# A change to a kernel

A Trainium2 kernel in raw Bass. Each change is traced through the code before it is run; then its result is given, and at the end why.

## The inputs

From the reference program:

~~~python
D_MODEL = 1024
BATCH = 1
SEQ = 256
DEPTH = 2
MIX_WIDTH = D_MODEL
A_HEADS = 8
A_HEAD_DIM = 64
IDX_HEADS = 8
IDX_DIM = 64
TOPK_MAX = 256
Q_BLOCK = 128
B_HEADS = 4
B_KEY_DIM = 64
B_VAL_DIM = 128
GATE_RANK = 16
GATE_TAU = 16.0
CHUNK = 64
D_FF = 2816
N_EXPERTS = 8
TOP_K_EXPERTS = 2
MOE_BLOCK = 256
N_DENSE = (DEPTH + 1) // 2
N_MOE = DEPTH // 2
DN_ALPHA = (2 * DEPTH) ** 0.25
DN_BETA = (8 * DEPTH) ** -0.25
NORM_EPS = 1e-5
A_Q_W = A_HEADS * A_HEAD_DIM
A_K_W = A_HEAD_DIM
A_V_W = A_HEAD_DIM
I_Q_W = IDX_HEADS * IDX_DIM
I_K_W = IDX_DIM
I_W_W = IDX_HEADS
B_Q_W = B_HEADS * B_KEY_DIM
B_K_W = B_HEADS * B_KEY_DIM
B_V_W = B_HEADS * B_VAL_DIM
B_G_W = B_HEADS * B_VAL_DIM
B_A_W = GATE_RANK
SEG_WIDTHS = (A_Q_W, A_K_W, A_V_W, I_Q_W, I_K_W, I_W_W, B_Q_W, B_K_W, B_V_W, B_G_W, B_A_W)
VALUE_SEGS = (2, 8)
PROJ_WIDTH = A_Q_W + A_K_W + A_V_W + I_Q_W + I_K_W + I_W_W + B_Q_W + B_K_W + B_V_W + B_G_W + B_A_W
kernel_name = 'hybrid_dsa_gla_deepnorm_moe'
def setup_inputs(seed: int = 0) -> dict:
    key = jax.random.key(seed)
    ks = jax.random.split(key, 20)
    f32 = jnp.float32
    nrm = lambda k, shape: jax.random.normal(k, shape, f32)
    col_scale = jnp.concatenate([
        jnp.full((w,), DN_BETA if i in VALUE_SEGS else 1.0, f32) for i, w in enumerate(SEG_WIDTHS)])
    return {
        'x': nrm(ks[0], (BATCH, SEQ, D_MODEL)),
        'c': nrm(ks[1], (BATCH, D_MODEL)),
        'w_in': nrm(ks[2], (DEPTH, D_MODEL, PROJ_WIDTH)) * (D_MODEL ** -0.5) * col_scale,
        'w_a2': nrm(ks[3], (DEPTH, GATE_RANK, B_HEADS * B_KEY_DIM)) * (GATE_RANK ** -0.5),
        'b_a': 0.1 * nrm(ks[4], (DEPTH, B_HEADS * B_KEY_DIM)),
        'gla_norm_g': 1.0 + 0.1 * nrm(ks[5], (DEPTH, B_VAL_DIM)),
        'w_out': nrm(ks[6], (DEPTH, MIX_WIDTH, D_MODEL)) * (MIX_WIDTH ** -0.5) * DN_BETA,
        'w_mod': nrm(ks[7], (DEPTH, D_MODEL, 6 * D_MODEL)) * (D_MODEL ** -0.5) * 0.1,
        'b_mod': 0.01 * nrm(ks[8], (DEPTH, 6 * D_MODEL)),
        'ln_g': 1.0 + 0.1 * nrm(ks[9], (DEPTH, 2, D_MODEL)),
        'ln_b': 0.02 * nrm(ks[10], (DEPTH, 2, D_MODEL)),
        'ffn_w_gate': nrm(ks[11], (N_DENSE, D_MODEL, D_FF)) * (D_MODEL ** -0.5),
        'ffn_w_up': nrm(ks[12], (N_DENSE, D_MODEL, D_FF)) * (D_MODEL ** -0.5),
        'ffn_w_down': nrm(ks[13], (N_DENSE, D_FF, D_MODEL)) * (D_FF ** -0.5) * DN_BETA,
        'w_router': nrm(ks[14], (N_MOE, D_MODEL, N_EXPERTS)) * (D_MODEL ** -0.5),
        'b_router': 0.01 * nrm(ks[15], (N_MOE, N_EXPERTS)),
        'moe_w_gate': nrm(ks[16], (N_MOE, N_EXPERTS, D_MODEL, D_FF)) * (D_MODEL ** -0.5),
        'moe_w_up': nrm(ks[17], (N_MOE, N_EXPERTS, D_MODEL, D_FF)) * (D_MODEL ** -0.5),
        'moe_w_down': nrm(ks[18], (N_MOE, N_EXPERTS, D_FF, D_MODEL)) * (D_FF ** -0.5) * DN_BETA,
    }
def setup_inputs(seed=0):
    import zlib
    import numpy as np
    out = dict(_drawn_inputs(seed))
    spreads = {}
    factors = {'b_a': 4.067, 'b_mod': 2.701, 'b_router': 21.744}
    for name, (base, spread) in spreads.items():
        noise = np.random.default_rng([zlib.crc32(name.encode()), seed]).standard_normal(out[name].shape)
        drawn = base * np.exp(spread * noise) if base else spread * noise
        out[name] = __import__('jax').numpy.asarray(drawn.astype(out[name].dtype))
    for name, factor in factors.items():
        out[name] = (out[name] * factor).astype(out[name].dtype)
    return out
~~~

## The kernel

This version passes the check below. Parts that the changes do not touch are left out, as marked.

~~~python
from contextlib import ExitStack
import concourse.bass as bass
from concourse import mybir
F32 = mybir.dt.float32
F32R = mybir.dt.float32r
I32 = mybir.dt.int32
ALU = mybir.AluOpType
ACT = mybir.ActivationFunctionType
AX = mybir.AxisListType
P = 128
D = 1024
KT = D // P
T = 256
TT = T // P
DEPTH = 2
# ... lines 16 to 28 left out
WMAX = 1024
NRAW = 14
# ... lines 31 to 34 left out
PER_EXPERT, FIRST = 35, 8
PER_PAIR = 2 * PER_EXPERT
# ... lines 37 to 50 left out
              (BV, 256), (BV + 256, 256), (BG, 256), (BG + 256, 256)]
NIN = len(W_IN_UNITS)
W_OUT_ORDER = (0, 2, 1, 3)
NU = NIN + len(W_OUT_ORDER)
# ... lines 55 to 61 stand in the diff
ROWS_DENSE, ROWS_MIX1 = 24, 64
ROWS_AT_STEP = (0, 5, 5, 5, 5, 4, 4, 4, 4, 4, 0)
MOD_AT_STEP = {3: 5, 5: 6, 6: 7, 8: 8}
FIRST_ROWS = [(1, k) for k in range(4)] + [(a, k + 4 * a) for k in range(4) for a in (1, 0)] + [(0, k) for k in range(4, 8)]
X_AFTER = (9, 11)
HF0, HF1, YC0, YC1, X0 = range(5)
NROWBUF = X0 + 8
# ... lines 69 to 75 stand in the diff
YT_BANK, YT_PAIR = (6, 7, 0, 3), (2, 3, 0, 1)
HEAD_GROUPS = [(0, range(p, 8, 2), 128) for p in range(2)] + [(1, range(g + p, g + p + 4, 2), 256) for g in (0, 4) for p in range(2)]
NG = len(HEAD_GROUPS)
def hybrid_decoder(nc, x, c, w_in, w_a2, b_a, gla_norm_g, w_out, w_mod, b_mod, ln_g, ln_b,
# ... lines 80 to 82 left out
    with ctx:
        top = [16640]
        def place(name, shape, dt=F32, at=None):
            size = 4
            for n in shape[1:]:
                size *= n
            size = (size + 31) // 32 * 32
            if at is None:
                at = top[0]
                top[0] += size
            return nc.alloc_sbuf_tensor_at(name, shape, dt, offset=at)
        def sem(name):
            return ctx.enter_context(nc.semaphore(name))
        x_sb = place("x_sb", [P, TT, D])
# ... lines 97 to 103 left out
        ycat = place("ycat", [P, TT, D])
        rows_at = top[0]
        g_row = place("g_row", [P, D])
        lng_row = place("lng_row", [P, D])
        lnb_row = place("lnb_row", [P, D])
        hidT_at = top[0]
# ... lines 110 to 127 left out
        modT = place("modT", [P, DEPTH * 48])
        ln_mod = place("ln_mod", [P, 3, 2, KT], at=stage_at)
        c_act = place("c_act", [P, KT])
# ... lines 131 to 151 left out
        over = top[0]
# ... lines 153 to 199 left out
        pT1 = place("pT1", [P, 16, P], at=hfull_at)
# ... lines 201 to 212 left out
        mod_first = place("mod_first", [P, KT, 2 * D], at=over)
        top[0] = spare_at
        mod_acc = [place(f"mod_acc{i}", [P, D]) for i in range(2)]
        assert top[0] <= 229344, top[0]
        mod_row = [[place(f"mod_row{l}_{i}", [P, D], at=at) for i, at in enumerate(
            [hfull_at, hfull_at + 4096, ycat_at, ycat_at + 4096] + [over + (32 if l else 48) * 1024 + 4096 * j for j in range(4 if l else 8)]
            + [over + 56 * 1024, over + 60 * 1024, over + 64 * 1024] * l)]
            for l in range(DEPTH)]
        u_at = [over - 48 * 1024, over - 40 * 1024, over - 8 * 1024, hidT_at]
        uh_at = [over - 32 * 1024, over - 24 * 1024, over - 16 * 1024]
        u_raw = [place(f"u_raw{i}", [P, KT, UNITC], at=at) for i, at in enumerate(u_at)]
        u_low = [place(f"u_low{i}", [P, KT, UNITC], F32R, at=at) for i, at in enumerate(u_at)]
        u_high = [place(f"u_high{i}", [P, KT, UNITC], F32R, at=at) for i, at in enumerate(uh_at)]
        raw_at = [over + 8192 * i for i in (0, 1, 2, 3, 6, 7, 8, 9, -6, -5, -4, -3, -2, -1)]
        assert over + 80 * 1024 <= end
        raw_w = [place(f"raw_w{i}", [P, 2, WMAX], at=raw_at[i]) for i in range(NRAW)]
        one_P = place("one_P", [P, TT, 2, SLOTS], F32R, at=over + 40 * 1024)
        heT = [place(f"heT{i}", [P, GROUPS, 8, 32], at=hidT_at + 3072 * i) for i in range(2)]
        he = place("he", [P, GROUPS, 256], at=hidT_at + 8192)
        xg = place("xg", [P, 2, KT, SLOTS], at=hTH_at)
        y_sum = place("y_sum", [P, D], at=hTL_at)
        last_G = place("last_G", [P, TT, GROUPS, P], at=hTL_at)
# ... lines 235 to 240 stand in the diff
        xL0 = place("xL0", [P, D], F32R, at=over + 36 * 1024)
        xL1 = place("xL1", [P, D], F32R, at=hfull_at + 4096)
        xH, xL = [xH0, xH1], [xL0, xL1]
        XB, XB_ORDER = ((4, 5), (6, 3)), ((0, 0), (1, 0), (1, 1), (0, 1))
        yH = place("yH", [P, D], F32R, at=hfull_at)
        yL = place("yL", [P, D], F32R, at=spare_at + 4096)
        gate3_row = mod_acc[0]
        bank = [ctx.enter_context(nc.psum_tensor(f"bank{i}", [P, 512], F32)) for i in range(8)]
        s = {}
        for name in """const c_ld x_ld stage_ld stage2_ld small_ld rows_ld wa2_ld pads stageT cols_rd cact mod_sum ik row_rd mod_ps modT x_ln xT_ps hfull hT_H hT_L
            brow_ld gn_ld wH wL proj evac idx_ps relu idxacc dve_chain act_chain pool_chain z_ps az decay
            qe ke kx_e kfac_rd gla_in hfull_a lnm wo at_ps at_sb at_msk o_ps ssq rms lg_ps lg_sb nmax pexp pt_ps pt_sb pv_ps ycat
# ... lines 253 to 265 stand in the diff
            return range(n, n + ROWS_AT_STEP[q])
        def row_landed(n):
            return 16 + 16 * sum(ROW_BUF[i] == ROW_BUF[n] for i in range(n + 1))
        def row_before(n):
# ... lines 270 to 291 left out
        def landed(first, g, ends):
            total = 0
            for i in range(first, g + 1, NRAW):
                n = i - FIRST
                q = n % PER_EXPERT
                down = DOWN_AT[0] <= q < GU_AT[2] or DOWN_AT[1] <= q < GU_AT[3] or q >= (DOWN_AT[2] if not ends or n < PER_EXPERT else GU_AT[3])
                total += 16 if n >= 0 and down else 32
            return total
        def slot_landed(pr, n, ends):
            g = FIRST + n
            return pr * landed(g, g + PER_PAIR - NRAW, False) + landed(g % NRAW, g, ends)
        @block.sync
        def _(sp):
            for i, (a, k) in enumerate(FIRST_ROWS):
                sp.dma_start(mod_first[:, k, a * D:(a + 1) * D], w_mod[0, k * P:(k + 1) * P, a * D:(a + 1) * D]).then_inc(mod_ld[i], 16)
# ... lines 307 to 311 left out
            def load_mod_rows(*rows):
                for n in rows:
                    m, l, a, k = MOD_ROWS[n]
                    mix = int(n >= ROWS_MIX1)
                    before = row_before(n)
                    if before is not None:
                        sp.wait_ge(s["row_rd"], before + 1)
                    if n == 0:
# ... lines 320 to 333 stand in the diff
                        sp.wait_ge(s["x_ln"], 2)
                    if n == ROWS_MIX1:
                        sp.wait_ge(s["x_ln"], 4)
                    sp.dma_start(mod_row[mix][ROW_BUF[n]][:], w_mod[l, k * P:(k + 1) * P, a * D:(a + 1) * D])\
                        .then_inc(row_ld[ROW_BUF[n]], 16)
            def unit_load(l, u):
                if u >= 4:
                    sp.wait_ge(s["proj"], l * NU + u - 3)
                elif l:
                    if u < 2:
                        sp.wait_ge(s["f_guL"], 2 * (STEPS - 2))
                    elif u == 2:
                        sp.wait_ge(s["f_gu"], 2 * (STEPS - 1))
                    else:
                        sp.wait_ge(s["f_d"], 4 * STEPS)
                for src, at in unit_parts(l, u):
# ... lines 350 to 356 stand in the diff
                    load_mod_rows(*rows_after_unit[l].get(u, ()))
            mixer_loads(0)
            def dense_gu(q):
                if q == 0:
                    sp.wait_ge(s["yT_L"], 4)
                elif q == 1:
                    sp.wait_ge(s["proj"], NU)
                elif q == 2:
                    sp.wait_ge(s["row_rd"], 22)
# ... lines 366 to 372 left out
            load_mod_rows(*range(14, ROWS_DENSE))
            dense_gu(0)
            dense_gu(1)
            for q in range(STEPS):
                if 1 <= q < STEPS - 1:
                    dense_gu(q + 1)
                if q >= 2:
                    sp.wait_ge(s["f_dL"], 2 * (q - 1))
                sp.dma_start(raw_d[q % 2][:], ffn_w_down[0, q * FC:(q + 1) * FC, :].rearrange("(k p) f -> p k f", p=P))\
# ... lines 382 to 388 stand in the diff
                if not isinstance(pr, int) or pr or n >= NRAW - FIRST:
                    sp.wait_ge(s["m_used"], pr * PER_PAIR + FIRST + n - NRAW + 1 + FREE)
            def load_gate_up(e, pr, n, c):
                f = slice(CHUNK_AT[c], CHUNK_AT[c] + CHUNK_W[c])
                for k in range(KT):
                    i = (FIRST + n + k) % NRAW
                    slot_free(pr, n + k)
                    rows = slice(k * P, (k + 1) * P)
                    sp.dma_start(raw_w[i][:, 0, 0:CHUNK_W[c]], mg[e, rows, f]).then_inc(m_ld[i], 16)
                    sp.dma_start(raw_w[i][:, 1, 0:CHUNK_W[c]], mu[e, rows, f]).then_inc(m_ld[i], 16)
            def load_down(e, pr, n, c):
                for a in (1, 0, *range(2, TILES[c] // 2)):
                    i = (FIRST + n + a) % NRAW
                    if a:
                        slot_free(pr, n + a)
                    first = CHUNK_AT[c] + a * 256
                    sp.dma_start(raw_w[i][:].rearrange("p j d -> p (j d)"),
                                 md[e, first:first + 256, :].rearrange("(p j) d -> p (j d)", j=2)).then_inc(m_ld[i], 16)
            def expert_loads(e, pr, par, following):
                n = par * PER_EXPERT
                for cc in (1, 2, 3):
                    if cc < 3:
                        load_gate_up(e, pr, n + GU_AT[cc], cc)
                    elif following is not None:
# ... lines 413 to 417 left out
            load_gate_up(0, 0, -FIRST, 0)
# ... lines 419 to 424 left out
            n_last = sp.value_load(npass_i[0:1, 1:2], min_val=LAST1, max_val=LAST2)
            with sp.If(npass > 1):
                with sp.Fori(1, npass) as p:
                    pair_loads(last, p * (NE // 2) - 1, 0)
# ... lines 429 to 434 stand in the diff
            sp.wait_ge(s["stored"], 16 * TT)
        @block.gpsimd
        def _(pool):
            n = [0]
            def link(ins):
                n[0] += 1
                ins.then_inc(s["pool_chain"], 1)
                pool.wait_ge(s["pool_chain"], n[0])
# ... lines 443 to 464 left out
            pool.memset(tick[:, 0:1], 0.0).then_inc(s["m_used"], FREE)
# ... lines 466 to 468 left out
            def load_rows(ph):
                l, k = ph // 2, ph % 2
                pool.dma_start(lng_row[:], ln_g[l, k:k + 1, :].broadcast_to([P, D])).then_inc(s["rows_ld"], 16)
                pool.dma_start(lnb_row[:], ln_b[l, k:k + 1, :].broadcast_to([P, D])).then_inc(s["rows_ld"], 16)
            def norm_power(ph):
                for t in range(TT):
                    pool.wait_ge(s["mv"], ph * TT + t + 1)
                    link(pool.tensor_scalar(veps[:, t:t + 1], mv[:, t, 1:2], EPS, None, ALU.add))
                    rows = pool.tensor_tensor(rstd[:, t:t + 1], veps[:, t:t + 1], half_neg[:, 0:1], ALU.pow)
                    if ph < 3:
                        link(rows)
                        rows = pool.tensor_scalar(shift_n[:, t:t + 1], mv[:, t, 0:1], rstd[:, t:t + 1], -1.0, ALU.mult, ALU.mult)
                    rows.then_inc(s["rstd"], 1)
            def gate_bias(l, a, row):
                pool.dma_start(row[:], b_mod[l:l + 1, a * D:(a + 1) * D].broadcast_to([P, D])).then_inc(s["brow_ld"], 16)
# ... lines 484 to 507 left out
            pool.wait_ge(s["mod_ps"], 10)
# ... lines 509 to 512 left out
            pool.memset(ycat[:], 0.0).then_inc(s["m_acc"], 4)
            pool.wait_ge(s["m_end"], 1)
# ... lines 515 to 517 left out
        def _(act):
            A = nc.scalar.activation
            n = [0]
            def link(ins):
                n[0] += 1
                ins.then_inc(s["act_chain"], 1)
                act.wait_ge(s["act_chain"], n[0])
            act.wait_ge(s["c_ld"], 16)
            A(c_act[:], c_col[:], ACT.Silu).then_inc(s["cact"], 1)
# ... lines 527 to 614 left out
            def mixer(l):
# ... lines 616 to 662 left out
                act.wait_ge(s["row_rd"], 68 if l else 8)
# ... lines 664 to 723 left out
            def silu_chunk(pr, par, cc):
                E, w = pr * 2 + par, HALF[cc % 3]
                act.wait_ge(s["m_used"], pr * PER_PAIR + (FIRST + par * PER_EXPERT + GU_AT[cc] + KT if cc else KT) + FREE)
                if not isinstance(E, int) or E or cc:
                    act.wait_ge(s["m_tH"], E * 9 + 3 * cc)
                for g in range(GROUPS):
                    A(he[:, g, 0:w].rearrange("s (j b c) -> s j b c", b=2, c=32),
                      bank[g][:, 0:w].rearrange("s (j c b) -> s j b c", b=2, c=32), ACT.Silu).then_inc(s["m_silu"], 1)
# ... lines 732 to 735 left out
            def expert_rows(E, pr, n):
                act.wait_ge(s["m_used"], pr * PER_PAIR + FIRST + n + FREE)
                for g in range(GROUPS):
                    for h in range(2):
                        last = A(y_sum[32 * g:32 * g + 32, h * 512:h * 512 + 512], bank[3 + g][64 * h:64 * h + 32, :], ACT.Copy)
                    last.then_inc(s["m_y0"], 1)
                act.wait_ge(s["m_y1"], E + 1)
                for h in range(2):
                    cc = slice(h * 512, h * 512 + 512)
                    A(yH[0:SLOTS, cc], y_sum[0:SLOTS, cc], ACT.Copy).then_inc(s["m_yH"], 1)
            def slots_of_tokens(E):
                act.wait_ge(s["m_st"], E + 1)
                A(one_S[0:SLOTS, :], bank[7][0:SLOTS, 0:T], ACT.Copy).then_inc(s["m_S"], 1)
# ... lines 749 to 758 left out
            def act_expert(pr, par, final, ends):
                E = pr * 2 + par
                expert_rows(E, pr, par * PER_EXPERT)
                slots_of_tokens(E)
                silu_chunk(pr, par, 1)
                silu_chunk(pr, par, 2)
                if par and not final:
                    for r in range(4):
                        gathered(pr * 4 + 4, r)
                if not ends:
                    silu_chunk(pr, par, 3)
            act.wait_ge(s["npass"], 1)
            n_last = act.value_load(npass_i[0:1, 1:2], min_val=LAST1, max_val=LAST2)
            with act.Fori(0, n_last) as pr:
# ... lines 773 to 780 stand in the diff
            act.wait_ge(s["m_st"], n_last * 2 + 3)
            A(last_S[:, 0:2, :], bank[6][:].rearrange("p (g t) -> p g t", g=2), ACT.Copy)
            A(last_S[:, 2, :], bank[7][:, 0:T], ACT.Copy).then_inc(s["m_S"], 1)
        @block.tensor
        def _(pe):
            mm = nc.tensor.matmul
            def mm4(out_ap, lhsT, rhs, start, stop):
                for q in range(4):
                    p = slice(32 * q, 32 * q + 32)
                    last = mm(out_ap[p], lhsT[:, p], rhs, start=start, stop=stop)
# ... lines 791 to 812 left out
            def gate_sum(m, banks):
                for h, b in enumerate(banks):
                    last = mm(bank[b][:], ones[:, 0:P], mod_acc[m % 2][:, h * 512:(h + 1) * 512], start=True, stop=True)
                last.then_inc(s["mod_ps"], 1)
# ... lines 817 to 831 left out
            sum_chunk(ycat[:, 0, :], bank[6][:, 0:KT]).then_inc(s["mod_ps"], 1)
# ... lines 833 to 921 left out
            def mixer(l):
# ... lines 923 to 966 left out
                for h in range(B_HEADS):
                    e = slice(h * B_DV, (h + 1) * B_DV)
                    last = mm(bank[6][:, e], at_sb[:, 0, e], bv[:, 0, e], start=True, stop=True)
                last.then_inc(s["o_ps"], 1)
                for h in range(B_HEADS):
                    e = slice(h * B_DV, (h + 1) * B_DV)
                    mm(bank[7][:, e], at_sb[:, 1, e], bv[:, 1, e], start=True, stop=False)
                    last = mm(bank[7][:, e], at_sb[:, 2, e], bv[:, 0, e], start=False, stop=True)
# ... lines 975 to 978 left out
                last.then_inc(s["pv_ps"], 1)
# ... lines 980 to 995 left out
                last.then_inc(s["pv_ps"], 1)
# ... lines 997 to 1000 left out
                for part in (range(4, 8), range(0, 4)):
                    pe.wait_ge(s["yT_L"], 4 * l + (2 if part[0] else 4))
                    for i in range(2):
                        project_out(l, i, part)
                pe.wait_ge(s["row_rd"], 72 if l else 8)
                gate_sum(10 if l else 2, (1, 2))
                for t in range(TT):
                    for i in (2, 3):
                        project_out(l, i, range(4, 8), (t,))
                        project_out(l, i, range(0, 4), (t,))
                        if l == 0 and i == 2 + t:
# ... lines 1012 to 1020 stand in the diff
                return last
            def hidden_transposes(t, b):
                for j in range(2):
# ... lines 1024 to 1034 left out
            def gate_up_plain(t):
                for i, (k, raw) in enumerate((("g", raw_g), ("u", raw_u))):
                    pe.wait_ge(f_ld[k][1], 16)
                    for kt in KT_ORDER:
                        if i == 0:
                            token_tile(1, t, kt)
                        last = mm(bank[t][:, i * FC:(i + 1) * FC], hfull[:, kt, t * P:(t + 1) * P], raw[1][:, kt, :],
# ... lines 1042 to 1045 left out
            for q in range(STEPS):
# ... lines 1047 to 1070 left out
                if q < STEPS - 1:
                    pe.wait_ge(s["f_hid"], 2 * q + 1)
                    if q in MOD_AT_STEP:
                        m = MOD_AT_STEP[q]
                        pe.wait_ge(s["row_rd"], (m - 1) * KT)
                        pe.wait_ge(s["f_tL"], 2 * q)
                        sum_chunk(mod_acc[m % 2], bank[4][:, T:T + KT]).then_inc(s["mod_ps"], 1)
# ... lines 1078 to 1082 left out
            for t in range(2):
# ... lines 1084 to 1087 left out
                if t == 0:
# ... lines 1089 to 1091 left out
                    pe.wait_ge(s["row_rd"], ROWS_MIX1)
                    gate_sum(9, (0, 1))
                pe.wait_ge(s["f_tL"], 2 * q + 1 + t)
                for j in range(2):
                    pe.wait_ge(s["f_dL"], 2 * q + j + 1)
# ... lines 1097 to 1103 stand in the diff
                for k in range(4):
                    last = nc.tensor.transpose(bank[XB[t][h]][:, k * P:(k + 1) * P], hfull[:, 4 * h + k, t * P:(t + 1) * P], ident[:])
                last.then_inc(s["xb_ps"], 1)
# ... lines 1107 to 1126 left out
            def gather(r, b=6):
                for i in range(2):
                    kt = 2 * r + i
                    for j, part in enumerate((xH, xL)):
                        for t in range(TT):
                            last = mm(bank[b][:, i * 2 * SLOTS:(i + 1) * 2 * SLOTS], part[t][:, kt * P:(kt + 1) * P],
                                      one_P[:, t].rearrange("p i n -> p (i n)"), start=(j == 0 and t == 0), stop=(j == 1 and t == TT - 1))
                last.then_inc(s["xg_ps"], 1)
            def scatter(i, b):
                t, h = i // 2, i % 2
                tok, cc = slice(t * P, (t + 1) * P), slice(h * 512, (h + 1) * 512)
                mm(bank[b][:], one_S[0:SLOTS, tok], yH[0:SLOTS, cc], start=True, stop=False)
                mm(bank[b][:], one_S[0:SLOTS, tok], yL[0:SLOTS, cc], start=False, stop=True).then_inc(s["m_sc"], 1)
            def gate_up_tile(pr, n, k, c, i, ends=False):
                W = raw_w[(FIRST + n) % NRAW]
                pe.wait_ge(m_ld[(FIRST + n) % NRAW], slot_landed(pr, n, ends))
                cols = W[:, :, 0:CHUNK_W[c]].rearrange("k m (j r) -> k m j r", r=256)
                for g in range(GROUPS):
                    for q in range(4):
                        last = mm(bank[g][32 * q:32 * q + 32, 0:2 * HALF[c]].rearrange("s (m j r) -> s m j r", m=2, r=64),
                                  xg[:, i, k, 32 * g:32 * g + 32], cols[:, :, :, 64 * q:64 * q + 64], start=(k == 0), stop=(k == KT - 1))
                last.then_inc(s["m_used"], 1)
            def down_pairs(E, pr, par, n, c, pairing, ends):
                pe.wait_ge(s["m_tH"], E * 9 + 3 * c + 3)
                for a in range(TILES[c] // 2):
                    if pairing:
                        if a == 0:
                            pe.wait_ge(s["m_acc"], E * 4 + 8)
# ... lines 1155 to 1158 left out
                    W = raw_w[(FIRST + n + a) % NRAW]
                    pe.wait_ge(m_ld[(FIRST + n + a) % NRAW], slot_landed(pr, n + a, ends))
                    for g in range(GROUPS):
                        for q in range(4):
                            h, b = q // 2, q % 2
                            last = mm(bank[3 + g][32 * q:32 * q + 32, :], heT[(par + c) % 2][:, g, 2 * a + b, :], W[:, b, h * 512:(h + 1) * 512],
                                      start=(c == 0 and a == 0), stop=(c == 2 and a == TILES[c] // 2 - 1))
                    last.then_inc(s["m_used"], 1)
            def slot_transposes(E):
                pe.wait_ge(s["m_oS"], E + 1)
                for t in range(TT):
                    last = nc.tensor.transpose(bank[7][0:SLOTS, t * P:(t + 1) * P], one_G[:, t, :], ident[:])
                last.then_inc(s["m_st"], 1)
# ... lines 1172 to 1177 left out
            for k in range(KT):
                if k % 2 == 0:
                    pe.wait_ge(s["xg"], k // 2 + 1)
                gate_up_tile(0, k - FIRST, k, 0, 0)
            pe.wait_ge(s["npass"], 1)
            n_last = pe.value_load(npass_i[0:1, 1:2], min_val=LAST1, max_val=LAST2)
            def pe_expert(pr, par, final, ends):
                E = pr * 2 + par
                for cc in (1, 2, 3):
                    if cc < 3 or not ends:
                        if cc == 3 and par:
                            pe.wait_ge(s["xg"], pr * 4 + 8)
                        pe.wait_ge(s["m_hid"], E * 9 + 3 * cc)
                        for k in range(KT):
                            gate_up_tile(pr, par * PER_EXPERT + GU_AT[cc] + k, k, cc % 3, par if cc < 3 else 1 - par, ends)
                            if cc == 1 and k == 1:
                                pe.wait_ge(s["m_acc"], E * 4 + 4)
                                slot_transposes(E)
                            if cc == 1 and k == 4:
                                pe.wait_ge(s["m_S"], E + 1)
                                pe.wait_ge(s["m_yL"], E * 2 + 2)
                                scatter(0, 6)
                                scatter(1, 7)
                            if cc == 2 and k == 2:
                                pe.wait_ge(s["m_acc"], E * 4 + 6)
# ... lines 1203 to 1205 left out
                    if cc == 3 and ends:
                        pe.wait_ge(s["m_acc"], E * 4 + 8)
                        pe.wait_ge(s["m_oS"], E + 2)
                        for g in range(GROUPS):
# ... lines 1210 to 1215 stand in the diff
                pe_expert(pr, 1, False, False)
            pe_expert(n_last, 0, True, False)
            pe_expert(n_last, 1, True, True)
            n_done = n_last * 2 + 2
            pe.wait_ge(s["m_S"], n_done + 1)
            for t in range(TT):
                for g in range(GROUPS):
                    if t == 0:
                        pe.wait_ge(s["m_y1"], n_done + g + 1)
                    for h in range(2):
                        half = slice(64 * h, 64 * h + 64)
                        last = mm(bank[(6, 0)[t] + h][:], last_S[half, g, t * P:(t + 1) * P], y_last[half, g, :],
                                  start=(g == 0), stop=(g == GROUPS - 1))
                        if g == GROUPS - 1:
                            last.then_inc(s["m_sc"], 1)
        @block.vector
        def _(dve):
            V = nc.vector
            n = [0]
            def link(ins):
                n[0] += 1
                ins.then_inc(s["dve_chain"], 1)
                dve.wait_ge(s["dve_chain"], n[0])
            def conditioning(l, a, o):
                c0 = 48 * l + 8 * a
                return V.scalar_tensor_tensor(out=modT[:, c0:c0 + 8], in0=o, scalar=0.0 if a % 3 == 0 else 1.0,
                                              in1=cols[:, c0:c0 + 8], op0=ALU.add, op1=ALU.add)
            dve.wait_ge(s["cact"], 1)
            before = [0, 0]
            for i, (a, k) in enumerate(FIRST_ROWS):
                dve.wait_ge(mod_ld[i], 16)
                w, acc = mod_first[:, k, a * D:(a + 1) * D], ycat[:, a, :]
                if k == 0:
                    last = V.tensor_scalar(acc, w, c_act[:, 0:1], None, ALU.mult)
                else:
                    dve.wait_ge(s["dve_chain"], before[a])
                    last = V.scalar_tensor_tensor(out=acc, in0=w, scalar=c_act[:, k:k + 1], in1=acc,
                                                  op0=ALU.mult, op1=ALU.add)
# ... lines 1254 to 1263 left out
            dve.wait_ge(s["mod_ps"], 1)
            for a in range(2):
                last = conditioning(0, a, bank[6][:, a * KT:(a + 1) * KT])
            last.then_inc(s["modT"], 1)
            dve.wait_ge(s["modT"], 1)
            def gate_apply(m, banks, row):
                dve.wait_ge(s["mod_ps"], m)
                dve.wait_ge(s["brow_ld"], 16 * (GATES[m] + 1))
                for h, b in enumerate(banks):
                    cc = slice(h * 512, (h + 1) * 512)
                    last = V.scalar_tensor_tensor(out=row[:, cc], in0=bank[b][:], scalar=1.0, in1=row[:, cc],
                                                  op0=ALU.add, op1=ALU.add)
                last.then_inc(s["modT"], 1)
            def modulate_first():
                for kt in range(KT):
                    dve.wait_ge(s["xT_ps"], kt // 2 + 1)
                    V.tensor_scalar(hfull[:, kt, :], bank[kt // 2][:, (kt % 2) * T:(kt % 2 + 1) * T],
                                    modT[:, 8 + kt:9 + kt], modT[:, kt:kt + 1], ALU.mult, ALU.add).then_inc(s["hfull"], 1)
            def modulate(ph, t):
                dve.wait_ge(s["xT_ps"], 4 * ph + 2 * t + 2)
                b = bank[TOKEN_BANK[ph][t][0]]
                for kt in range(4):
                    V.tensor_scalar(hfull[:, kt, t * P:(t + 1) * P], b[:, kt * P:(kt + 1) * P], ln_mod[:, ph - 1, 0, kt:kt + 1],
                                    ln_mod[:, ph - 1, 1, kt:kt + 1], ALU.mult, ALU.add).then_inc(s["hfull"], 1)
            def norm_and_modulation(ph):
                base = 48 * ((ph + 1) // 2) + 24 * ((ph + 1) % 2)
                sc = modT[:, base + 8:base + 16]
                V.tensor_tensor(ln_mod[:, ph, 0, :], ln_cols[:, 8 * ph:8 * ph + 8], sc, ALU.mult)
                link(V.tensor_tensor(ln_mod[:, ph, 1, :], ln_cols[:, 32 + 8 * ph:40 + 8 * ph], sc, ALU.mult))
                V.tensor_tensor(ln_mod[:, ph, 1, :], ln_mod[:, ph, 1, :], modT[:, base:base + 8], ALU.add).then_inc(s["lnm"], 1)
# ... lines 1294 to 1300 left out
            def condition_rows(rows):
                for n in rows:
                    m, l, a, k = MOD_ROWS[n]
                    row, acc = mod_row[int(n >= ROWS_MIX1)][ROW_BUF[n]], mod_acc[m % 2][:]
                    dve.wait_ge(row_ld[ROW_BUF[n]], row_landed(n))
                    if n:
                        dve.wait_ge(s["row_rd"], n)
                    if k == 0:
                        if m >= 4:
                            dve.wait_ge(s["mod_ps"], m - 2)
                        last = V.tensor_scalar(acc, row[:], c_act[:, 0:1], None, ALU.mult)
                    else:
                        last = V.scalar_tensor_tensor(out=acc, in0=row[:], scalar=c_act[:, k:k + 1], in1=acc,
                                                      op0=ALU.mult, op1=ALU.add)
                    last.then_inc(s["row_rd"], 1)
# ... lines 1316 to 1322 left out
            def layer_norm(ph, terms):
                dve.wait_ge(s["modT"], (2, 9, 10)[ph])
# ... lines 1325 to 1327 left out
                for t in range(TT):
                    terms(t)
                    link(V.scalar_tensor_tensor(out=ycat[:, t, :], in0=x_sb[:, t, :], scalar=ALPHA, in1=ycat[:, t, :],
                                                op0=ALU.mult, op1=ALU.add))
                    for h in range(2):
                        last = V.bn_stats(stats[:, t, h, :], ycat[:, t, h * 512:(h + 1) * 512])
                    link(last)
                    V.bn_aggr(mv[:, t, :], stats[:, t]).then_inc(s["mv"], 1)
                    if ph == 0 and t == 0:
                        dve.wait_ge(s["mod_ps"], 4)
# ... lines 1338 to 1345 stand in the diff
                    low_of_tokens(ph + 1)
            def norm_out(ph):
                for t in range(TT):
                    dve.wait_ge(s["x_n"], TT * ph + t + 1)
                    link(V.tensor_tensor(x_sb[:, t, :], ycat[:, t, :], lng_row[:], ALU.mult))
                    V.tensor_tensor(x_sb[:, t, :], x_sb[:, t, :], lnb_row[:], ALU.add).then_inc(s["x_ln"], 1)
            def indexer(l):
                for k, (t, heads, keys) in enumerate(HEAD_GROUPS):
                    dve.wait_ge(s["relu"], l * NG + k + 1)
                    for i, h in enumerate(heads):
# ... lines 1356 to 1358 left out
                        else:
                            last = V.scalar_tensor_tensor(out=score[t][:], in0=src, scalar=iw[:, t, h:h + 1],
                                                          in1=score[t][:], op0=ALU.mult, op1=ALU.add)
# ... lines 1362 to 1365 left out
                for t in range(TT):
                    last = V.tensor_tensor(score[t][:], score[t][:], ahead[:, P:T] if t == 0 else ahead[:], ALU.add)
                link(last)
            def select(t, halfway=None):
# ... lines 1370 to 1375 left out
                link(V.tensor_tensor(dsel[t][:], score[t][:], dist[:, P:T] if t == 0 else dist[:], ALU.add))
            def decay(l):
                dve.wait_ge(s["z_ps"], l + 1)
                dve.wait_ge(s["az"], l + 1)
                for pr in range(2):
                    last = V.tensor_scalar(dec1[:, pr, :], bank[6][:, pr * T:(pr + 1) * T],
                                           cols[:, 104 + 2 * l + pr:105 + 2 * l + pr], 0.0, ALU.add, ALU.min)
# ... lines 1383 to 1385 left out
                for pr in range(2):
                    last = V.tensor_tensor_scan(bT[:, pr, :], ones[:], dec1[:, pr, :], 0.0, ALU.mult, ALU.add)
# ... lines 1388 to 1433 left out
            def attended(l, t, b):
                dve.wait_ge(s["pv_ps"], l * TT + t + 1)
# ... lines 1436 to 1446 left out
            def mixer(l):
# ... lines 1448 to 1458 left out
                else:
                    condition_rows(range(0, 2))
                low_unit(l, U_IQ1)
                if l == 0:
                    condition_rows(range(2, 4))
# ... lines 1464 to 1469 left out
                condition_rows(range(64, 66) if l else range(4, 6))
# ... lines 1471 to 1479 left out
                condition_rows(range(66, 69) if l else range(6, 9))
# ... lines 1481 to 1490 left out
                for i, b in enumerate(YT_BANK):
                    dve.wait_ge(s["yT_H"], 4 * l + i + 1)
                    k = slice(2 * YT_PAIR[i], 2 * YT_PAIR[i] + 2)
                    V.tensor_tensor(hT_L[:, k, :], bank[b][:].rearrange("p (a t) -> p a t", a=2),
                                    hT_H[:, k, :].bitcast(F32), ALU.subtract).then_inc(s["yT_L"], 1)
                    if i == 1:
# ... lines 1497 to 1507 stand in the diff
                    for h in range(2):
                        dve.wait_ge(s["proj" if t else "wo"], l * NU + NIN + 3 + h if t else 2 * l + 1 + h)
                        cc = slice(h * 512, (h + 1) * 512)
# ... lines 1511 to 1528 left out
            for q in range(STEPS):
# ... lines 1530 to 1548 left out
                condition_rows(step_rows(q))
                dve.wait_ge(s["f_tH"], 2 * q + 1)
                if q in MOD_AT_STEP:
                    conditioning(*MODS[MOD_AT_STEP[q] - FIRST_MOD], bank[4][:, T:T + KT]).then_inc(s["modT"], 1)
# ... lines 1553 to 1558 left out
            gate_apply(9, (0, 1), g_row)
# ... lines 1560 to 1587 left out
            V.tensor_tensor(sel[:], oh1[:], oh2[:], ALU.add).then_inc(s["sel"], 1)
# ... lines 1589 to 1618 left out
            link(V.tensor_scalar(npass_f[:, 1:2], npass_f[:, 0:1], float(SLOTS), 1.0, ALU.is_gt, ALU.add))
            for p in range(2, PASSES):
                link(V.tensor_scalar(npass_f[:, 2:3], npass_f[:, 0:1], float(p * SLOTS), None, ALU.is_gt))
                link(V.tensor_tensor(npass_f[:, 1:2], npass_f[:, 1:2], npass_f[:, 2:3], ALU.add))
            link(V.tensor_scalar(npass_f[:, 2:3], npass_f[:, 1:2], NE / 2.0, -1.0, ALU.mult, ALU.add))
            V.tensor_copy(npass_i[:], npass_f[:, 1:3]).then_inc(s["npass"], 1)
            dve.wait_ge(s["expd"], 1)
            link(V.tensor_scalar(v2[:, 4, :], v2[:, 3, :], 1.0, None, ALU.add))
# ... lines 1627 to 1631 left out
            for p in range(PASSES):
                last = V.tensor_tensor(gate_tab[:, :, 1 + p * NE:1 + (p + 1) * NE], gate[:], tmp[:], ALU.add)
            norm_out(2)
            def hidden_chunk(pr, par, cc):
                E, w = pr * 2 + par, HALF[cc % 3]
                def blocks(g):
                    dve.wait_ge(s["m_hid"], E * 9 + 3 * cc + (g + 1))
                    V.transpose(heT[(par + cc) % 2][:, g, 0:w // 32, :].rearrange("s n c -> s (n c)"), he[:, g, 0:w]).then_inc(s["m_tH"], 1)
                for g in range(GROUPS):
                    dve.wait_ge(s["m_silu"], E * 9 + 3 * cc + g + 1)
                    h = he[:, g, 0:w].rearrange("s (j b c) -> s j b c", b=2, c=32)
                    V.tensor_tensor(h, h, bank[g][:, w:2 * w].rearrange("s (j c b) -> s j b c", b=2, c=32), ALU.mult).then_inc(s["m_hid"], 1)
# ... lines 1644 to 1646 left out
            def expert_rows(E):
                for g in range(GROUPS):
                    dve.wait_ge(s["m_y0"], E * GROUPS + (g + 1))
                    for h in range(2):
                        a = y_sum[32 * g:32 * g + 32, h * 512:h * 512 + 512]
                        last = V.tensor_tensor(a, a, bank[3 + g][64 * h + 32:64 * h + 64, :], ALU.add)
                last.then_inc(s["m_y1"], 1)
                for h in range(2):
                    dve.wait_ge(s["m_yH"], E * 2 + (h + 1))
                    cc = slice(h * 512, (h + 1) * 512)
                    V.tensor_tensor(yL[0:SLOTS, cc], y_sum[0:SLOTS, cc], yH[0:SLOTS, cc].bitcast(F32), ALU.subtract)\
                        .then_inc(s["m_yL"], 1)
            def accumulate(E, quarters, banks):
                for i, b in zip(quarters, banks):
                    t, h = i // 2, i % 2
                    a = ycat[:, t, h * 512:(h + 1) * 512]
                    dve.wait_ge(s["m_sc"], E * 4 + (i + 1))
                    if i == 0:
                        dve.wait_ge(s["m_acc"], E * 4 + 4)
# ... lines 1666 to 1671 stand in the diff
                expert_rows(E)
                accumulate(E, (0, 1), (6, 7))
                hidden_chunk(pr, par, 1)
# ... lines 1675 to 1682 stand in the diff
            with dve.Fori(0, n_last) as pr:
                dve_expert(pr, 0, False, False)
                dve_expert(pr, 1, False, False)
            n_done = n_last * 2 + 2
            dve.wait_ge(s["xg"], n_done * 2)
            V.memset(tick[:, 6:7], 0.0).then_inc(s["m_end"], 1)
            dve_expert(n_last, 0, True, False)
            dve_expert(n_last, 1, True, True)
            for t in range(TT):
                last = V.tensor_scalar(last_G[:, t].rearrange("p g (q s) -> p g q s", q=4),
                                       slot_id[:, 0:SLOTS].rearrange("p (g s) -> p g s", g=GROUPS).unsqueeze(2).broadcast_to([P, GROUPS, 4, 32]),
# ... lines 1694 to 1699 stand in the diff
                                            op0=ALU.mult, op1=ALU.add))
            dve.wait_ge(s["g3"], 2)
            dve.wait_ge(s["m_used"], n_last * PER_PAIR + FIRST + PER_PAIR - KT + FREE)
            for g in range(GROUPS):
                V.tensor_tensor(y_last[:, g, :], bank[3 + g][:], gate3_half[:], ALU.mult).then_inc(s["m_y1"], 1)
            for t in range(TT):
                accumulate(n_done, (2 * t, 2 * t + 1), ((6, 7), (0, 1))[t])
                dve.wait_ge(s["m_acc"], n_done * 4 + 6 + 2 * t)
# ... lines 1708 to 1717 left out
            for t in range(TT):
                dve.wait_ge(s["rstd"], 3 * TT + t + 1)
                V.scalar_tensor_tensor(out=x_sb[:, t, :], in0=x_sb[:, t, :], scalar=rstd[:, t:t + 1], in1=lnb_row[:],
                                       op0=ALU.mult, op1=ALU.add).then_inc(s["x_ln"], 1)
_INS = ["x", "c", "w_in", "w_a2", "b_a", "gla_norm_g", "w_out", "w_mod", "b_mod", "ln_g", "ln_b",
        "ffn_w_gate", "ffn_w_up", "ffn_w_down", "w_router", "b_router", "moe_w_gate", "moe_w_up", "moe_w_down"]
_OUTS = [((1, T, D), "float32")]
# ... lines 1725 to 1739 left out
~~~

## The check

Each version is built for the chip and then run in the instruction-level simulator with its race detector on. The run must end, and the outputs must be finite and agree with the reference within bounds. A version can fail by a data race, a semaphore race, a deadlock, NaN or inf, wrong values, a read of memory that it has not written, or a refusal by the build. The simulator fills memory that was never written with NaN and refuses most reads of bytes that still belong to an earlier tile.

## Change 1, to the kernel above

~~~diff
--- before.py
+++ after.py
@@ -55,7 +55,7 @@
 PLAIN = 2
 NSPLIT = NU - PLAIN
 KW = 200
-MODS = [(0, 2), (0, 3), (0, 4), (1, 0), (1, 1), (1, 3), (1, 4), (0, 5), (1, 2), (1, 5)]
+MODS = [(0, 2), (0, 3), (0, 4), (1, 0), (1, 1), (1, 3), (1, 4), (0, 5), (1, 2)]
 FIRST_MOD = 2
 GATES = {2: 0, 9: 1, 10: 2, 11: 3}
 MOD_ROWS = [(m + FIRST_MOD, l, a, k) for m, (l, a) in enumerate(MODS) for k in range(KT)]
@@ -69,7 +69,7 @@
 HF, YC = [HF0, HF1], [YC0, YC1]
 ROW_BUF = (YC + YC + YC + HF + [YC0, X0 + 4, X0 + 2, X0 + 3] + HF + [X0 + i for i in range(8)] + HF
            + (HF + YC) * 10
-           + YC + HF + [YC0, X0 + 6, X0 + 4, X0 + 5] + HF + [X0 + i for i in range(4)] + HF)
+           + YC + HF + [YC0, X0 + 6, X0 + 4, X0 + 5])
 PT_BANK = (6, 7, 0, 1, 3, 0)
 TOKEN_BANK = {1: ((1, 2), (4, 5)), 2: ((0, 1), (2, 3)), 3: ((1, 2), (0, 3))}
 KT_ORDER = (4, 5, 6, 7, 0, 1, 2, 3)
@@ -235,6 +235,8 @@
         gate3_half = place("gate3_half", [P, 512], at=hTL_at + 4096)
         last_S = place("last_S", [P, GROUPS, T], at=hTH_at)
         y_last = place("y_last", [P, GROUPS, 512], at=hfull_at)
+        gate3_acc = place("gate3_acc", [P, D], at=over + 42 * 1024)
+        ones_late = place("ones_late", [P, P], at=hidT_at + 8192 + 3072)
         score, dsel, prob, relu = [score0, score1], [dsel0, dsel1], [prob0, prob1], [relu_a, relu_b]
         xH0 = place("xH0", [P, D], F32R, at=rows_at)
         xH1 = place("xH1", [P, D], F32R, at=over + 32 * 1024)
@@ -253,13 +255,14 @@
             yT_ps yT_H yT_L mv rstd x_n g3 stored
             f_guH f_guL f_gu f_silu f_hid f_t f_tH f_tL f_dH f_dL f_d
             rt_ps lg8 expd sel rank_ps npass lg_rd xb_ps xsplit xsplitL G xg_ps xg
-            m_used m_silu m_hid m_tH m_oS m_st m_S m_sc m_acc m_y0 m_y1 m_yH m_yL m_end""".split():
+            m_used m_silu m_hid m_tH m_oS m_st m_S m_sc m_acc m_y0 m_y1 m_yH m_yL m_end g_rows""".split():
             s[name] = sem("s_" + name)
         row_ld = [sem(f"s_row_ld{i}") for i in range(NROWBUF)]
         mod_ld = row_ld + [sem(f"s_mod_ld{i}") for i in range(NROWBUF, len(FIRST_ROWS))]
         w_ld = [sem(f"s_w_ld{i}") for i in range(4)]
         f_ld = {k: [sem(f"s_f_ld_{k}{i}") for i in range(3)] for k in "gud"}
         m_ld = [sem(f"s_m_ld{i}") for i in range(NRAW)]
+        g_ld = [sem(f"s_g_ld{i}") for i in range(4)]
         block = ctx.enter_context(nc.Block())
         def step_rows(q):
             n = ROWS_DENSE + sum(ROWS_AT_STEP[:q])
@@ -320,14 +323,12 @@
                         sp.wait_ge(s["mod_ps"], 1)
                     if n in (6, 66):
                         sp.wait_ge(s["proj"], mix * NU + U_KEYS + 1)
-                    if n in (12, 72):
-                        sp.wait_ge(s["pv_ps"], 2 * mix + 2)
+                    if n == 12:
+                        sp.wait_ge(s["pv_ps"], 2)
                     if n in (9, 69):
                         sp.wait_ge(s["at_ps"], 3 * mix + 3)
                     if n == 14:
                         sp.wait_ge(s["pv_ps"], 2)
-                    if n == 74:
-                        sp.wait_ge(s["yT_L"], 8)
                     if n == ROWS_DENSE:
                         sp.wait_ge(s["hT_L"], 4)
                         sp.wait_ge(s["f_gu"], 2)
@@ -350,7 +351,7 @@
                     sp.dma_start(u_raw[u % 4][:, :, at:at + src.shape[-1]], src.rearrange("(k p) f -> p k f", p=P))\
                         .then_inc(w_ld[u % 4], 16)
             rows_after_unit = ({3: (0, 1), 4: (2, 3), 5: (4, 5), 8: (6, 7), 9: (8, 9, 10, 11), 15: (12, 13)},
-                               {5: (64, 65), 8: (66, 67), 9: (68, 69, 70, 71), 15: (72, 73)})
+                               {5: (64, 65), 8: (66, 67), 9: (68, 69, 70, 71)})
             def mixer_loads(l):
                 for u in range(NU):
                     unit_load(l, u)
@@ -382,7 +383,6 @@
                     .then_inc(f_ld["d"][q % 2], 16)
                 load_mod_rows(*step_rows(q))
             mixer_loads(1)
-            load_mod_rows(*range(74, len(MOD_ROWS)))
             mg, mu, md = moe_w_gate[0], moe_w_up[0], moe_w_down[0]
             sp.wait_ge(s["yT_L"], 8)
             def slot_free(pr, n):
@@ -429,6 +429,11 @@
                     with sp.Fori(0, last) as pair:
                         pair_loads(pair, p * (NE // 2) + pair, pair * 2 + 2)
             pair_loads(last, n_last, None)
+            for i in range(4):
+                n = PER_PAIR - KT + i
+                slot_free(n_last, n)
+                sp.dma_start(raw_w[(FIRST + n) % NRAW][:], w_mod[1, 2 * i * P:2 * (i + 1) * P, 5 * D:6 * D].rearrange("(j p) d -> p j d", p=P))\
+                    .then_inc(g_ld[i], 16)
             for t in range(TT):
                 sp.wait_ge(s["x_ln"], 7 + t)
                 sp.dma_start(out[0, t * P:(t + 1) * P, :], x_sb[:, t, :]).then_inc(s["stored"], 16)
@@ -773,8 +778,8 @@
                 act_expert(pr, 0, False, False)
                 act_expert(pr, 1, False, False)
             act_expert(n_last, 0, True, False)
+            act_expert(n_last, 1, True, True)
             act.wait_ge(s["modT"], 11)
-            act_expert(n_last, 1, True, True)
             for h in range(2):
                 p = slice(64 * h, 64 * h + 64)
                 A(gate3_half[p, :], gate3_row[p, h * 512:(h + 1) * 512], ACT.Copy).then_inc(s["g3"], 1)
@@ -1012,9 +1017,6 @@
                             m = i + 1
                             pe.wait_ge(s["row_rd"], (m - 1) * KT)
                             sum_chunk(mod_acc[m % 2], bank[3 * t][:, 0:KT]).then_inc(s["mod_ps"], 1)
-                        elif l and t and i == 2:
-                            pe.wait_ge(s["row_rd"], len(MOD_ROWS))
-                            gate_sum(11, (0, 3))
             def gate_up(b, sH, sL, buf):
                 for kt in range(KT):
                     last = mm3(b[:], sH(kt), sL(kt), gu_H[buf][:, kt, :], gu_L[buf][:, kt, :], kt == 0, kt == KT - 1)
@@ -1097,7 +1099,6 @@
                     down(t, j, ybank[t], False, j == 1).then_inc(s["f_d"], 1)
             mixer(1)
             transposed_tile(3, 0)
-            pe.wait_ge(s["modT"], 11)
             transposed_tile(3, 1)
             def tokens_back(i):
                 t, h = XB_ORDER[i]
@@ -1210,6 +1211,11 @@
                             for t in range(TT):
                                 last = nc.tensor.transpose(bank[6 + g // 2][:, g % 2 * T + t * P:g % 2 * T + (t + 1) * P], last_G[:, t, g, :], ident[:])
                         last.then_inc(s["m_st"], 1)
+                        pe.wait_ge(s["m_hid"], E * 9 + 9)
+                        pe.wait_ge(s["g_rows"], 1)
+                        for h in range(2):
+                            last = mm(bank[h][:], ones_late[:], gate3_acc[:, h * 512:(h + 1) * 512], start=True, stop=True)
+                        last.then_inc(s["mod_ps"], 1)
                     down_pairs(E, pr, par, par * PER_EXPERT + DOWN_AT[cc - 1] - (KT if cc == 3 and ends else 0), cc - 1, pairing, ends)
             with nc.Fori(0, n_last, engines=[pe.engine], hint_back_edge=True) as pr:
                 pe_expert(pr, 0, False, False)
@@ -1338,8 +1344,6 @@
                         conditioning(0, 4, bank[3][:, 0:KT]).then_inc(s["modT"], 1)
                         dve.wait_ge(s["modT"], 4)
                         norm_and_modulation(0)
-                if ph == 2:
-                    gate_apply(11, (0, 3), gate3_row)
                 for t in range(TT):
                     modulate(ph + 1, t)
                 if ph < 2:
@@ -1497,11 +1501,12 @@
                         low_unit(l, NIN + 1)
                 condition_rows(range(69, 72) if l else range(9, 12))
                 low_unit(l, NIN + 2)
-                condition_rows(range(72, 76) if l else range(12, 16))
+                if l == 0:
+                    condition_rows(range(12, 16))
                 gate_apply(10 if l else 2, (1, 2), g_row)
                 low_unit(l, NIN + 3)
-                condition_rows(range(76, 80) if l else range(16, 24))
                 if l == 0:
+                    condition_rows(range(16, 24))
                     dve.wait_ge(s["mod_ps"], 3)
                     conditioning(0, 3, bank[0][:, 0:KT]).then_inc(s["modT"], 1)
                 def terms(t):
@@ -1666,6 +1671,19 @@
                     V.scalar_tensor_tensor(out=a, in0=bank[b][:], scalar=gate_tab[:, t, bass.ds(E, 1)],
                                            in1=a, op0=ALU.mult, op1=ALU.add).then_inc(s["m_acc"], 1)
             hidden_chunk(0, 0, 0)
+            def gate_rows(rows):
+                for k in rows:
+                    dve.wait_ge(g_ld[k // 2], 16)
+                    row = raw_w[(FIRST + PER_PAIR - KT + k // 2) % NRAW][:, k % 2, :]
+                    if k == 0:
+                        last = V.tensor_scalar(gate3_acc[:], row, c_act[:, 0:1], None, ALU.mult)
+                    else:
+                        last = V.scalar_tensor_tensor(out=gate3_acc[:], in0=row, scalar=c_act[:, k:k + 1], in1=gate3_acc[:],
+                                                      op0=ALU.mult, op1=ALU.add)
+                    if k < KT - 1:
+                        link(last)
+                    else:
+                        last.then_inc(s["g_rows"], 1)
             def dve_expert(pr, par, final, ends):
                 E = pr * 2 + par
                 one_hot(E, "m_oS")
@@ -1675,8 +1693,13 @@
                 accumulate(E, (2, 3), (6, 7))
                 if par and not final:
                     pair_one_hot(E + 2)
+                if ends:
+                    V.memset(ones_late[:], 1.0)
+                    gate_rows(range(0, 4))
                 hidden_chunk(pr, par, 2)
-                if not ends:
+                if ends:
+                    gate_rows(range(4, KT))
+                else:
                     hidden_chunk(pr, par, 3)
             dve.wait_ge(s["npass"], 1)
             n_last = dve.value_load(npass_i[0:1, 1:2], min_val=LAST1, max_val=LAST2)
@@ -1694,6 +1717,8 @@
                                        rank_tab[:, t, bass.ds(n_done, 1)], None, ALU.is_equal)
             last.then_inc(s["m_oS"], 1)
             dve.wait_ge(s["m_acc"], n_done * 4 + 4)
+            gate_apply(11, (0, 1), gate3_row)
+            dve.wait_ge(s["modT"], 11)
             for t in range(TT):
                 link(V.tensor_tensor(ycat[:, t, :], ycat[:, t, :], gate3_row[:], ALU.mult))
                 link(V.scalar_tensor_tensor(out=ycat[:, t, :], in0=x_sb[:, t, :], scalar=ALPHA, in1=ycat[:, t, :],
~~~

### Trace

1. The diff, hunk by hunk.
   - `MODS` loses `(1, 5)`, so `MOD_ROWS` goes from 80 to 72.
   - `ROW_BUF` loses its last 8 entries.
   - New tiles are `gate3_acc` at `over + 42K` and `ones_late` at `hidT_at + 11264`.
   - New semaphores are `g_rows` and `g_ld[0..3]`.
   - SP drops the waits tied to n = 72 and 74, the loads of rows 72 and 73 after unit 15, and `load_mod_rows(*range(74, len(MOD_ROWS)))`.
   - SP adds four gate-row loads into raw slots after `pair_loads(last, n_last, None)`.
   - ACT moves `modT` 11 behind the last expert.
   - PE drops `gate_sum(11, (0, 3))` and the `modT` 11 wait before `transposed_tile(3, 1)`, and adds two matmuls into banks 0 and 1 in the last expert.
   - DVE drops `gate_apply(11, (0, 3), …)` and rows 72..79, adds `memset(ones_late)` and `gate_rows`, and applies gate 11 at the tail.

2. Row table. 8 + 4 + 2 + 8 + 2 = 24, plus 40 = 64, plus `YC + HF` = 68, plus `[YC0, X0 + 6, X0 + 4, X0 + 5]` = 72. This equals 9*8, so the lengths match. Rows 68..71 use YC0, X0+6, X0+4 and X0+5.

3. Late loads. n = 62..65, so the slots are (8+62..65)%14 = 0..3. In the last expert, uses n = 47..54 are chunk 2's gate/up tiles, 55..58 its second down chunk and 59..61 the shifted last down (35+32-8). `slot_free(n_last, 62)` wants `m_used` to cover use 56, which is n = 48, tile k=1 of chunk 2. The last one wants k=4. Each slot's previous PE reader has therefore completed. The separate `g_ld` leaves the `m_ld` counts alone.

4. Contents. The load puts row j*128+p of block i at `[p, j]`, and `gate_rows` uses `k // 2`, `k % 2` and `c_act[:, k]`, so k = 2i+j matches. The first trip, k=0, writes `gate3_acc`. Trips 0..6 are linked, and trip 7 raises `g_rows` to 1. Is `c_act` still alive? Rows were conditioned with it while the mixer's unit tiles filled `over-48K..over`, the same range as raw slots 8..13, so those slots do not cover it.

5. Space of the new tiles. With `GROUPS` = 3 and 96 slots, `one_P` ends at over+40960+1536 = over+42496. `gate3_acc` runs from over+43008 to over+47104, and raw slot 4 begins at over+49152. `he` is 3072 bytes, so `ones_late` starts exactly at its end. Which other tiles lie at those offsets is in left-out lines. Both are written by DVE before PE reads them: PE waits `g_rows` 1, raised by a later DVE instruction, and the Trainium skill gives VectorE a strict FIFO queue.

6. Can the end deadlock? DVE's `gate_rows(range(0, 4))` needs the loads freed by k=1 and k=2 of chunk 2, and PE reaches those before its wait for `m_acc` E*4+6. PE's `g_rows` wait needs DVE past `hidden_chunk(pr, par, 2)`, which needs PE's chunk 2, already issued, and ACT's silu. ACT's `modT` 11 needs DVE's tail, which needs PE's `mod_ps`. None of those needs ACT's later `last_S` copies. The cycle does not exist on the printed lines.

7. Banks 0 and 1. PE waits `m_hid` E*9+9, the last multiplication of chunk 2, so the DVE and ACT reads of those banks are over. `gate_apply(11, (0, 1), gate3_row)` reads them before any `m_y1` of the tail, and PE's final writes into bank 0 for t=1 come after `m_y1` waits. `mod_ps` and `modT` each reach 11 from one increment. `gate3_row` keeps its bias at `mod_acc[0]`, a range already held live through the experts before. `transposed_tile(3, 1)` loses `modT` 11, which guarded banks 0 and 3 against a gate read that is gone.

8. Waits that left with SP's removed loads. `load_mod_rows` does `sp.wait_ge(s["row_rd"], before + 1)`. Old row 78 used HF0, last used by row 72, so SP waited `row_rd` 73. Old row 79 waited 74. Both preceded the expert loads and proved that rows 69, 70 and 71 had been consumed by DVE.

9. Who now proves that? The addresses come first. For layer 1, `mod_row` index 8 (X0+4) is over+56K, index 9 (X0+5) is over+60K and index 10 (X0+6) is over+64K. `raw_at` entries 4..7 are 6, 7, 8 and 9 times 8192, so slot 5 is over+56K..64K and slot 6 is over+64K..72K. Rows 70 and 71 lie in slot 5 and row 69 lies in slot 6.

10. `load_gate_up(0, 0, -FIRST, 0)` fills slots 0..7. Its `slot_free` calls have pr = 0 and n from -8 to -1, below `NRAW - FIRST` = 6, so they wait for nothing. The printed SP wait before it is `sp.wait_ge(s["yT_L"], 8)`. Does that come after the row reads? In DVE's mixer the loop over `YT_BANK` raises `yT_L` to 8 at i=3, and only afterwards stands `condition_rows(range(69, 72) if l else range(9, 12))`. So the wait can pass before rows 69..71 are read.

11. Could `mixer_loads(1)` close it? Its last unit, u = NU-1, waits `proj` at `NU + NU - 4`, which is NU+NIN. That counts input units, before the output projections. The last `row_before` waits are for rows 68..71 themselves, loaded after unit 9, and those prove only earlier rows. PE's `row_rd` 72 wait holds PE, not SP, and nothing SP awaits before `load_gate_up(0, 0, -FIRST, 0)` follows it. Lines 413 to 417 are not shown. They begin inside `expert_loads`, and no printed line there restores the order.

12. What follows. The DMA of k=5 into `raw_w[5][:, 0, …]`, and the one of k=6 into slot 6, are unordered against DVE's reads of rows 69..71 at the same bytes. DMA and VectorE are ordered only by semaphores, and the Trainium skill says a DMA's only ordering is its completion semaphore, with waits made by the issuer before it issues. An early weight load would put expert weights into gate 10's sum.

13. Weighing. The late gate path, steps 3 to 7, closes on its counts. The fault is the lost `row_rd` order before the first expert load, which the race detector should report well before the tail runs. The forecast is a data race, with the unseen lines 413 to 417 as the remaining doubt.

Verdict before the run: it fails with a data race (chance of passing: 19 in 100).

### Result

The version failed with a data race.

~~~text
RaceCondition: Single-core race (core 0)
WRITE(raw_w5_200) without proper synchronization with prior op READ(mod_row1_8_181) which is DVE instruction #503, but this WRITE is only synchronized with DVE instructions through #501. The current op is SDMA packets on HWDGE queue of SP (qSPDynamicHW) engines 0,1,2,3,4,5,6,7,8,9,10,11,12,13,14,15 (#170 on engine 0).
Prior Instruction I-10204 : DVE TensorScalarPtr wait:S[s_row_rd]>=70 out=[dt.float32@mod_acc0_159_set:[[1024, 128], [1, 1024]]] in=[dt.float32@mod_row1_8_181_set:[[1024, 128], [1, 1024]], dt.float32@c_act_76_set+6:[[8, 128], [1, 1]], dt.float32@mod_acc0_159_set:[[1024, 128], [1, 1024]]] op0=AluOpType.mult reverse0=False op1=AluOpType.add reverse1=False apply_transpose=False is_tensor_scalar_addr=False is_scalar_tensor_tensor=True is_tensor_tensor_scan=False negate_second_output=False  update:S[s_row_rd]++1
Current Instruction I-520 :  SP DMACopy out=[dt.float32@raw_w5_200_set:[[2048, 128], [1, 1024]]] in=[dt.float32@in_moe_w_gate_dram_set+1802240:[[2816, 128], [1, 1024]]] queue=qSPDynamicHW mode=Copy oob_is_err=True cce_op=AluOpType.bypass single_packet=False ant_dge_precooked=True  update:S[s_m_ld5]+=16
~~~

## Trying a fix

Steps 8 to 12 found it: the write to raw_w5, over+56K, is row 70's buffer mod_row1_8, read by DVE #503 while SP covers #501. SP needs a later DVE count; modT 10 follows rows 69 to 71 and low_unit NIN+2, which old row_rd 74 also covered.

~~~diff
--- before.py
+++ after.py
@@ -385,4 +385,5 @@
             mixer_loads(1)
             mg, mu, md = moe_w_gate[0], moe_w_up[0], moe_w_down[0]
+            sp.wait_ge(s["modT"], 10)
             sp.wait_ge(s["yT_L"], 8)
             def slot_free(pr, n):
~~~

gate_apply(10) raises modT to 10 after DVE has read rows 69 to 71, so slots 5 and 6 are filled only afterwards. Every mixer unit has been issued by then, and neither PE's gate sum nor DVE's gate step needs an expert weight, so no cycle arises. The remaining risk is what the race hid: the space of gate3_acc and ones_late against left-out tiles, and waits on gate 11 in left-out lines. Chance of passing: 77 in 100.

The patched version passed the check.

The run confirms that the added order closes the race and that no second fault lay behind it in the simulator; the patched version was not run on a chip. The patch cures the fault but orders more than rows 69 to 71 need: a wait for `row_rd` 72 would cover their reads. With `modT` 10, the first expert loads also come after `low_unit(l, NIN + 2)`, as they did under the old `row_rd` 74, and after gate 10's sum and apply, which the old waits did not require.

## Why change 1 failed

The deciding rule follows from the message and from the Trainium skill's page "DMA: Bandwidth & Descriptors", which puts a DMA's waits on its issuer: a DMA is ordered after another engine's read of its bytes only when the issuer waits, directly or through a chain of other engines' waits, on a semaphore count that proves the read complete, such as one that this read or a later compute instruction of its engine raised. Before the change the waits of rows 78 and 79, deleted with their loads, did so. On a chip, weights could overwrite the row and corrupt gate 10; whether timing does so is not run.

The trace in hindsight. The forecast was right. Steps 8 to 10 decided it.

Step 12 is false in part: the DMA "into `raw_w[5][:, 0, …]`" and the one of k=6 do not reach all of "rows 69..71". `raw_w[5][:, 0]` covers row 70 and slot 6 covers row 69; row 71, at over+60K, is hit by the `mu` DMA into `raw_w[5][:, 1]`.

Steps 11 and 13 left lines 413 to 417 open; the result settles that nothing there restored the order. Step 5 rested on left-out placements, and the patched version, which keeps both tiles, passed. Its sentence that the other tiles at those offsets are in left-out lines is false in part: the printed `mod_first`, from `over` to `over+64K`, spans `gate3_acc`.

To carry over. When a change deletes the last loads of a queue, list the buffer-reuse waits that went with them, and check whether the next DMA into aliased bytes still waits, directly or through another engine's wait, on a count raised by the last reader or by a later compute instruction of that engine. A count that only an earlier instruction raised does not cover the read.
